# A change to a kernel

A Trainium2 kernel in raw Bass. Each change is traced through the code before it is run; then its result is given, and at the end why.

## The inputs

From the reference program:

~~~python
D_MODEL = 1024
BATCH = 1
SEQ = 512
DEPTH = 1
DEC_BATCH = 8
DEC_SEQ = 1
PAST_LEN = 2048
PAGE_SIZE = 128
F32 = jnp.float32
EPS = 1e-6
N_META = 16
N_BRANCH = 4
BRANCH_W = D_MODEL // N_BRANCH
HA = 4
DVA = BRANCH_W // HA
DQA = DVA // 2
QBLK = 128
HB = 4
DKB = BRANCH_W // HB
DVB = BRANCH_W // HB
RET_CHUNK = 128
ROPE_BASE = 10000.0
WC = BRANCH_W
HC = 4
BWC = WC // HC
CONV_W = 4
LRU_C = 8.0
HD = 4
DVD = BRANCH_W // HD
DKD = DVD // 2
GLA_RANK = 16
GLA_TAU = 16.0
GLA_CHUNK = 16
N_GROUPS = 4
EXP_PER_GROUP = 4
N_EXPERTS = N_GROUPS * EXP_PER_GROUP
TOP_K_IN = 2
D_EXPERT = 256
SPLITS = (HA * 2 * DQA, HA * 2 * DQA, HA * DVA,
          HB * DKB, HB * DKB, HB * DVB, HB * DVB,
          WC, WC,
          HD * DKD, HD * DKD, HD * DVD, HD * DVD, GLA_RANK)
IN_W = sum(SPLITS)
kernel_name = 'hybrid_diffattn_retention_rglru_gla_hmoe_step'
~~~

The reference program's inputs, by name, type and shape:

~~~text
x_prompt: float32 [1, 512, 1024]
x_sample: float32 [8, 1, 1024]
cache_k_a: float32 [1, 160, 128, 4, 64]
cache_v_a: float32 [1, 160, 128, 4, 64]
state_ret: float32 [1, 8, 4, 64, 64]
state_lru_h: float32 [1, 8, 256]
state_lru_conv: float32 [1, 8, 3, 256]
state_gla: float32 [1, 8, 4, 32, 64]
page_table: int32 [8, 16]
meta: float32 [16, 1024]
norm1: float32 [1, 1024]
w_in: float32 [1, 1024, 3088]
qn: float32 [1, 32]
kn: float32 [1, 32]
lam: float32 [1, 4, 32]
an: float32 [1, 64]
rn: float32 [1, 64]
conv_w: float32 [1, 4, 256]
conv_b: float32 [1, 256]
lru_wa: float32 [1, 4, 64, 64]
lru_ba: float32 [1, 256]
lru_wx: float32 [1, 4, 64, 64]
lru_bx: float32 [1, 256]
lru_lam: float32 [1, 256]
gla_w2: float32 [1, 16, 128]
gla_b: float32 [1, 128]
gn: float32 [1, 64]
w_branch: float32 [1, 4, 256, 1024]
w_merge: float32 [1, 1024, 4096]
b_merge: float32 [1, 4096]
w_out: float32 [1, 1024, 1024]
norm2: float32 [1, 1024]
rg_w: float32 [1, 1024, 4]
rg_b: float32 [1, 4]
re_w: float32 [1, 1024, 16]
re_b: float32 [1, 16]
ex_w1: float32 [1, 16, 1024, 256]
ex_w3: float32 [1, 16, 1024, 256]
ex_w2: float32 [1, 16, 256, 1024]
~~~

## The kernel

This version passes the check below. Parts that the changes do not touch are left out, as marked.

~~~python
from contextlib import ExitStack
import concourse.bass as bass
from concourse import mybir
F32 = mybir.dt.float32
I32 = mybir.dt.int32
ALU = mybir.AluOpType
ACT = mybir.ActivationFunctionType
X = mybir.AxisListType.X
P = 128
DM = 1024
KT = DM // P
META, SEQ, DEC = 16, 512, 8
L = META + SEQ
T = L + DEC
HT = T // 2
N = SEQ + DEC
HN = N // 2
NB = 5
TAIL = L - 4 * P
H = 4
PAST, PAGE = 2048, 128
PAGES = PAST // PAGE
HALF = PAGES // 2
SLOTS = PAGES + 1
XT = L + 2 * DEC
NV = 2
# ... lines 27 to 32 stand in the diff
EPS = 1e-6
LAM0 = 0.8 - 0.6
NEG = -1.0e30
C_ID, C_PERM, C_B32, C_B64, C_ONE = 0, 128, 256, 384, 512
# ... lines 37 to 40 left out
C_MASK = C_DT + H * L
C_DEC = C_MASK + 144
# ... lines 43 to 49 stand in the diff
V_WA = V_ST + 64
V_WX = V_WA + 256
# ... lines 52 to 55 left out
PROJ = (["AQ0", "AQ1", "AK0", "AK1", "V0", "V1", "V2", "V3", "AMS0", "AMS1", "AMS2", "AMS3",
# ... lines 57 to 67 left out
N_IN = len(CHUNKS)
MERGES = [f"G{n}{m}" for n in "BC" for m in range(KT)] + [f"GD{m}" for m in range(KT)] + [f"GA{m}" for m in range(KT)]
# ... lines 70 to 76 stand in the diff
        def sem(name):
            return ctx.enter_context(nc.semaphore(name))
        def scratch(name, shape):
            return nc.dram_tensor(name, shape, F32, kind="Internal").ap()
# ... lines 81 to 87 stand in the diff
        ring = sb("ring", RING * WCH)
        sgd = sb("sgd", KT * N)
        qk = sb("qk", 8 * T)
        bg, cg, dr = sb("bg", 2 * T), sb("cg", 2 * T), sb("dr", 2 * T)
        cx = sb("cx", 2 * (L + 3))
        dqk = sb("dqk", 2 * XT)
        dv = sb("dv", 2 * XT)
        ea = sb("ea", NV * XT)
        vtok = sb("vtok", NB * 512)
        br = sb("br", 8 * N)
        kv = sb("kv", SLOTS * 256)
        tmp = sb("tmp", 4288)
        qb = sb("qb", 2144)
        sgt = sb("sgt", 2 * N)
# ... lines 102 to 107 stand in the diff
        def vv(at, n=1, rows=slice(0, P)):
            return vec[rows, at:at + n]
        def view(t, off, *dims):
            n = 1
            for d in dims:
                n *= d
            a = t[:, off:off + n]
            if len(dims) == 1:
                return a
            names = "abcd"[:len(dims)]
            return a.rearrange(f"p ({' '.join(names)}) -> p {' '.join(names)}", **dict(zip(names[1:], dims[1:])))
        ident = cc(C_ID, P)
        xnv, xraw = view(xn, 0, KT, T), view(tmp, 0, KT, T)
        tT = view(xn, 0, KT, N)
        aqk, bqk = view(qk, 0, 4, T), view(qk, 4 * T, 4, T)
        acc = view(qk, 0, KT, N)
# ... lines 124 to 134 left out
        asq, arr = view(tmp, 0, 4, T), view(tmp, 4 * T, 4, T)
# ... lines 136 to 150 left out
        sc = small[:, 136:200]
# ... lines 152 to 157 left out
        qk8 = sgt[0:DEC, 0:512]
        vb = view(tmp, 0, 2, NV, XT)
# ... lines 160 to 174 stand in the diff
        x_sq, x_used = sem("x_sq"), sem("x_used")
        xms, xsd, xn_ok = sem("xms"), sem("xsd"), sem("xn_ok")
        pj, pj_free = sem("pj"), sem("pj_free")
        a_sq, a_ok = sem("a_sq"), sem("a_ok")
        t8, t8_ev, s_qk, s_v = sem("t8"), sem("t8_ev"), sem("s_qk"), sem("s_v")
        sco, smx, sexp, scomb = sem("sco"), sem("smx"), sem("sexp"), sem("scomb")
        swt, swt_ev, sav, sav_ev = sem("swt"), sem("swt_ev"), sem("sav"), sem("sav_ev")
        rot_ok, conv_ok = sem("rot_ok"), sem("conv_ok")
        at_s, at_w, at_o, ob_ev = sem("at_s"), sem("at_w"), sem("at_o"), sem("ob_ev")
        kt_t, kd_ok, st_mm, st_ev = sem("kt_t"), sem("kd_ok"), sem("st_mm"), sem("st_ev")
        rs_ok, ro_mm, b_raw = sem("rs_ok"), sem("ro_mm"), sem("b_raw")
        b_cen, b_sq, br_ok = sem("b_cen"), sem("b_sq"), sem("br_ok")
        c_par, c_act, c_q, c_ok, c_out = sem("c_par"), sem("c_act"), sem("c_q"), sem("c_ok"), sem("c_out")
        mg, mg_used = sem("mg"), sem("mg_used")
        kv_ld = [sem("kv_ld0"), sem("kv_ld1")]
        k_used, v_used = sem("k_used"), sem("v_used")
        s_mx, s_mxt, s_mx1, s_mxm, s_sub, s_exp, s_sum, s_tot, s_w = [sem(f"smp{i}") for i in range(9)]
        s_av, a_raw, a_osq = sem("s_av"), sem("a_raw"), sem("a_osq")
        la_z, la_e, la_m, dg_in, s_dv = sem("la_z"), sem("la_e"), sem("la_m"), sem("dg_in"), sem("s_dv")
        vb_ld = [sem("vb_ld0"), sem("vb_ld1")]
# ... lines 195 to 209 stand in the diff
            def __call__(self, ins):
                self.n += 1
                ins.then_inc(self.s, 1)
# ... lines 213 to 215 left out
        def fold(a, w):
            return a.rearrange("p (a b) -> p a b", a=2)
        POOL_OUTS = 4
        @block.sync
        def _(sp):
            def reader_done(c):
                name = CH[c]
                if name in MERGES and name[1] != "D":
                    sp.wait_ge(pj, AT["P" + name[1:]] + 1)
# ... lines 225 to 231 stand in the diff
                name = CH[c]
                if c >= RING:
                    reader_done(c - RING)
                if name in CHUNKS:
                    src, n = w_in[c], 1024
                elif name in MERGES:
                    src, n = w_mg[c - N_IN], 1280
                elif name.startswith("DP"):
                    src, n = w_dp[int(name[2])], 1024
                else:
                    src, n = w_out[int(name[2])], 1024
# ... lines 243 to 319 left out
            while c < len(CH):
# ... lines 321 to 355 stand in the diff
                pe.wait_ge(w_ld[c % RING], 16 * (c // RING + 1))
            def wsl(c, k, n=P):
                s = c % RING * WCH
                return ring[:, s + k * P:s + k * P + n]
            def free(t):
                if t >= 2:
                    pe.wait_ge(pj_free, t - 1)
# ... lines 363 to 603 left out
            for m in range(KT):
# ... lines 605 to 607 left out
                if m == 0:
                    pe.wait_ge(br_ok, 3)
# ... lines 610 to 613 left out
            stat("DOS", cc(C_B32, P), [osq[:, t, :] for t in range(2)], HN)
            pe.wait_ge(br_ok, 4)
# ... lines 616 to 681 stand in the diff
            act.dma_start(cst[:, :], const_d).then_inc(ld_c, 16)
            act.dma_start(vec[:, :], vec_d).then_inc(ld_v, 16)
            act.wait_ge(ld_x, 16)
            for k in range(KT):
                if k >= 2:
                    act.wait_ge(xms, k - 1)
                act.activation(view(kv, (k % 2) * T, T), xraw[:, k, :], ACT.Square).then_inc(x_sq, 1)
            act.wait_ge(ld_c, 16)
            act.wait_ge(ld_v, 16)
            eps = cc(C_EPS)
# ... lines 692 to 867 left out
            for g in range(2):
                act.activation(osq[:, g, :], brv[:, 6 + g, :], ACT.Square).then_inc(d_sq, 1)
            copy("DOS", osd[:, 0, :], HN, ACT.Sqrt, bias=eps, scale=0.5)
            for m in range(KT):
                i = 3 * KT + m
                act.wait_ge(mg_used, i - 1)
# ... lines 874 to 900 stand in the diff
            tt, ts, stt = dve.tensor_tensor, dve.tensor_scalar, dve.scalar_tensor_tensor
# ... lines 902 to 905 left out
            dve.tensor_reduce(sc[:, 1:3], lp, X, ALU.add).then_inc(par, 1)
# ... lines 907 to 950 left out
            def combine(s):
# ... lines 952 to 961 left out
                stt(prb[:, s % 2, 0, 0:n], prb[:, s % 2, 0, 0:n], r[:, 0:1], prb[:, s % 2, 1, 0:n], ALU.mult, ALU.subtract)\
                   .then_inc(scomb, 1)
# ... lines 964 to 969 stand in the diff
                dve.wait_ge(pj_free, AT[f"ROT{i}"] + 1)
                link(tt(rot[:, i % 2, :], rot[:, i % 2, :], cc(C_SIN, T), ALU.mult))
                link(tt(bqk[:, i, :], bqk[:, i, :], cc(C_COS, T), ALU.mult))
                tt(bqk[:, i, :], bqk[:, i, :], rot[:, i % 2, :], ALU.add).then_inc(rot_ok, 1)
            def conv(t):
                dve.wait_ge(pj_free, AT[f"CX{t}"] + 1)
# ... lines 976 to 1090 left out
            def a_norm():
                for t in range(2):
                    dve.wait_ge(pj_free, AT[f"AOS{t}"] + 1)
                    link(dve.reciprocal(osd[:, t, :], osd[:, t, :]))
                    ins = stt(brv[:, t, :], brv[:, t, :], sc[:, 22:23], osd[:, t, :], ALU.mult, ALU.mult)
# ... lines 1096 to 1100 left out
            dve.wait_ge(pj_free, AT["DOS"] + 1)
            link(dve.reciprocal(osd[:, 0, :], osd[:, 0, :]))
            for g in range(2):
# ... lines 1104 to 1118 stand in the diff
            link(tt(l_, ps[R, 6, 0:NB * 32].rearrange("p (b n) -> p b n", b=NB)[:, :, 0:20],
                    vec[R, V_RB:V_RB + 20].unsqueeze(1).to_broadcast([RB, NB, 20]), ALU.add))
            r = [rt[R, i, :, :] for i in range(20)]
            one = [rt[R, i, :, 0:1] for i in range(20)]
# ... lines 1123 to 1130 left out
            tt(r[0], gl, one[2].to_broadcast([RB, NB, 4]), ALU.subtract).then_inc(r1, 1)
            link(tt(r[3], gl, one[2].to_broadcast([RB, NB, 4]), ALU.is_equal))
            first_of(r[4], r[3], one[5])
# ... lines 1134 to 1140 stand in the diff
            link(dve.tensor_reduce(r[7], ge.rearrange("p b g e -> p b e g"), X, ALU.add))
# ... lines 1142 to 1146 left out
            tt(one[1], one[12], one[8], ALU.subtract).then_inc(r1, 1)
            link(tt(r[13], r[11], one[12].to_broadcast([RB, NB, 4]), ALU.is_equal))
            first_of(r[14], r[13], one[5])
            dve.wait_ge(r2, 2)
            link(ts(one[15], one[1], 1.0, None, ALU.add))
# ... lines 1152 to 1180 stand in the diff
            pool.memset(cxv[:, :, 0:3], 0.0)
            pool.memset(dqv[:, L:XT:2], 0.0)
            pool.memset(dkv[:, L:XT:2], 1.0)
            pool.memset(dvv[:, :, L:XT:2], 0.0)
# ... lines 1185 to 1190 stand in the diff
            pool.dma_start(o["v"][0:4 * P, :].rearrange("(b p) c -> p b c", p=P), vt[:, 0:4, 0:256]).then_inc(outs, 16)
            pool.dma_start(o["v"][4 * P:T, :], vt[0:T - 4 * P, 4, 0:256]).then_inc(outs, 16)
            pool.wait_ge(la_e, NV)
            for i in range(NV):
                ins = pool.memset(ea[:, i * XT:i * XT + 1], 0.0)
            ins.then_inc(ea_ok, 1)
# ... lines 1197 to 1233 left out
            pool.wait_ge(g_st, GROUPS)
# ... lines 1235 to 1240 stand in the diff
    import numpy as np
# ... lines 1242 to 1250 left out
    pos = np.concatenate([np.arange(L), np.full(DEC, PAST)]).astype(np.float32)
# ... lines 1252 to 1261 left out
    for b in range(NB):
        for h in range(H):
            at = np.minimum(b * P + p, L - 1)
            c[:, C_DEC + b * H + h] = np.exp((L - 1 - at) * lgam[h])
    for t in range(2):
# ... lines 1267 to 1274 stand in the diff
    import concourse.bacc as bacc
# ... lines 1276 to 1285 left out
    w_in = np.concatenate([aq, ak, av, bv, bq, bk, bg_, cx_, cg_, dq, dk, dv_, dr_], 1)
    w_in = w_in.reshape(KT, P, N_IN, P).transpose(2, 1, 0, 3).reshape(N_IN, P, 1024)
# ... lines 1288 to 1290 left out
    wbt = wb.reshape(4, 2, P, KT, P).transpose(0, 3, 2, 1, 4)
# ... lines 1292 to 1303 stand in the diff
    v[:, V_N1:V_N1 + 8], v[:, V_N2:V_N2 + 8] = cols(a["norm1"][0]), cols(a["norm2"][0])
# ... lines 1305 to 1309 left out
    for at, name in ((V_CB, "conv_b"), (V_BA, "lru_ba"), (V_BX, "lru_bx"), (V_LL, "lru_lam")):
# ... lines 1311 to 1317 left out
    for at, name in ((V_WA, "lru_wa"), (V_WX, "lru_wx")):
# ... lines 1319 to 1327 left out
    vcache = a["cache_v_a"][0].reshape(-1, PAGE, 256)
# ... lines 1329 to 1335 stand in the diff
        arrays["in_" + name] = arr
        args.append(nc.dram_tensor("in_" + name, arr.shape, mybir.dt.from_np(arr.dtype), kind="ExternalInput").ap())
    o = {k: nc.dram_tensor("out_" + k, s, F32, kind="ExternalOutput").ap() for k, s in _OUT.items()}
# ... lines 1339 to 1345 stand in the diff
    g = r["gla"]
# ... lines 1347 to 1353 left out
    return tuple(np.ascontiguousarray(t) for t in outs)
~~~

## The check

Each version is built for the chip and then run in the instruction-level simulator with its race detector on. The run must end, and the outputs must be finite and agree with the reference within bounds. A version can fail by a data race, a semaphore race, a deadlock, NaN or inf, wrong values, a read of memory that it has not written, or a refusal by the build. The simulator fills memory that was never written with NaN and refuses most reads of bytes that still belong to an earlier tile. The race detector takes semaphore waits and drains, with what follows from them, as order. Queue order serves between TensorE's matmuls and transposes, except in the row-tile case below; on another engine it does not order a compute instruction's write after an earlier compute instruction's read, whatever the distance. It also counts as data races, when nothing orders them, two engines on one PSUM bank and 32-partition quadrant, reads included; two matmuls from different row tiles of one tiling mode into one bank and quadrant; and two Pool instructions in which different Q7 cores both read or both write the same 16 partitions, the cores being counted from each operand's start partition. A wait on an engine's compute instruction covers its earlier compute instructions. Most reads of SBUF or PSUM bytes last written under another tensor's name are refused, padding included.

## Change 1, to the kernel above

~~~diff
--- before.py
+++ after.py
@@ -27,6 +27,8 @@
 GROUPS = 64 // NV
 NE = 16
 PAIRS = NE // 2
+OVER = 8
+ROWS = (NE + OVER) * P
 RB = N // NB
 WCH = 1280
 RING = 6
@@ -43,7 +45,9 @@
 C_GAM = C_DEC + NB * H
 C_NEW = C_GAM + 2
 C_EPS = C_NEW + 1
-C_W = C_EPS + 1
+C_LT = C_EPS + 1
+C_IO = C_LT + P
+C_W = C_IO + 16
 V_N1, V_N2, V_QN, V_KN, V_AN, V_RN, V_GN = 0, 8, 16, 17, 18, 19, 20
 V_CW, V_CB, V_BA, V_BX, V_LL, V_GB, V_BM, V_RB = 22, 30, 32, 34, 36, 38, 39, 71
 V_LAM, V_ST = 91, 219
@@ -70,7 +74,7 @@
 BR = {"A": 0, "B": 2, "C": 4, "D": 6}
 CH = CHUNKS + MERGES + ["DP0", "DP1"] + [f"WO{m}" for m in range(KT)]
 CAT = {name: i for i, name in enumerate(CH)}
-def program(nc, w_in, w_mg, w_dp, w_out, w_ex, xT_d, const_d, vec_d, ret0_d, gla0_d, kc, vc, pt, o):
+def program(nc, w_in, w_mg, w_dp, w_out, w_13, w_2, x_d, n2_d, xT_d, const_d, vec_d, ret0_d, gla0_d, kc, vc, pt, o):
     with ExitStack() as ctx:
         def sb(name, cols, dt=F32):
             return ctx.enter_context(nc.sbuf_tensor(name, [P, cols], dt))
@@ -81,7 +85,8 @@
         scr_qk = scratch("scr_qk", (DEC, 512))
         scr_v = scratch("scr_v", (DEC, 512))
         scr_dv = scratch("scr_dv", (256, XT))
-        scr_gate = scratch("scr_gate", (NE, N))
+        scr_x = scratch("scr_x", (ROWS, DM))
+        scr_y = scratch("scr_y", (ROWS, DM))
         cst = sb("cst", C_W)
         vec = sb("vec", V_W)
         xn = sb("xn", KT * T)
@@ -102,6 +107,7 @@
         g0 = sb("g0", 512)
         small = sb("small", 200)
         pts = ctx.enter_context(nc.sbuf_tensor("pts", [1, DEC * PAGES], I32))
+        itab = ctx.enter_context(nc.sbuf_tensor("itab", [P, 10 + OVER + 1], I32))
         ps = ctx.enter_context(nc.psum_tensor("ps", [P, 8, 512], F32))
         def cc(at, n=1, rows=slice(0, P)):
             return cst[rows, at:at + n]
@@ -160,15 +166,27 @@
         pbv = view(tmp, 2 * NV * XT, 2, NV, L)
         dg = view(sgd, 0, 2, T)
         das = sgt[0:16, 0:T]
-        hres = view(tmp, 0, KT, N)
-        sq = view(br, 0, KT, N)
-        hh = view(br, 0, 4, N)
-        gbc = view(br, 4 * N, 2, N)
-        si, rstd = view(sgd, 0, 2, N), view(sgd, 2 * N, N)
-        lg = view(sgd, 3 * N, NB, 20)
-        gate = view(sgd, 3 * N + 100, NB, NE)
-        rt = view(sgd, 3 * N + 180, 20, NB, 4)
-        gT = sgt[0:NE, 0:N]
+        hres = [view(tmp, b * DM, DM)[0:RB] for b in range(4)] + [bg[0:RB, 0:DM]]
+        tk = [view(xn, b * DM, DM)[0:RB] for b in range(4)] + [cg[0:RB, 0:DM]]
+        tT = view(qk, 0, KT, N)
+        n2row = dqk[0:RB, 0:DM]
+        lg = view(ea, 0, NB, 20)
+        rt = view(ea, 100, 20, NB, 4)
+        f1, f2, sel, pos = [view(dr, 80 * i, NB, 4, 4) for i in range(4)]
+        tot = view(dr, 320, NB, NE)
+        ecnt, eov, eend, edel = [view(dr, 400 + 16 * i, NE) for i in range(4)]
+        ecmp = view(dr, 464, OVER, NE)
+        pos_f, tab_f = view(dr, 600, 10), view(dr, 610, OVER + 1)
+        w13b = [view(kv, 0, KT, 512), view(br, 0, KT, 512)]
+        w2b = [view(sgd, 0, 2, DM), view(sgd, 2048, 2, DM)]
+        xe = [view(ring, DM * i, DM) for i in range(2)]
+        xeT = [view(ring, 2 * DM + DM * i, KT, P) for i in range(2)]
+        yb = [view(ring, 4 * DM + DM * i, 2, 512) for i in range(2)]
+        si = [view(ring, 6 * DM + 256 * i, 256) for i in range(2)]
+        hm = [view(ring, 6 * DM + 512 + 256 * i, 256) for i in range(2)]
+        hT = [view(cx, 256 * i, 2, P) for i in range(2)]
+        y1 = [view(kv, b * DM, DM)[0:RB] for b in range(4)] + [view(xn, 0, DM)[0:RB]]
+        y2 = [view(br, b * DM, DM)[0:RB] for b in range(4)] + [view(xn, DM, DM)[0:RB]]
         w_ld = [sem(f"w_ld{i}") for i in range(RING)]
         ld_x, ld_c, ld_v, ld_pt, ld_g0 = sem("ld_x"), sem("ld_c"), sem("ld_v"), sem("ld_pt"), sem("ld_g0")
         ld_rs, ld_q = sem("ld_rs"), sem("ld_q")
@@ -195,15 +213,25 @@
         vb_s0, g_scan, g_st, g_p, g_mm = sem("vb_s0"), sem("g_scan"), sem("g_st"), sem("g_p"), sem("g_mm")
         d_raw, d_sq = sem("d_raw"), sem("d_sq")
         wo, wo_free, ld_x2 = sem("wo"), sem("wo_free"), sem("ld_x2")
-        h_sq, n2, n2_sd, t_ok = sem("h_sq"), sem("n2"), sem("n2_sd"), sem("t_ok")
-        lgm, r1, r2, g_ok, g_t, g_ev = sem("lgm"), sem("r1"), sem("r2"), sem("g_ok"), sem("g_t"), sem("g_ev")
-        s_gate, gb_ld = sem("s_gate"), sem("gb_ld")
-        e_h1, e_s, e_h3, e_t, e_h, e_y, e_acc = [sem(f"e_{k}") for k in ("h1", "s", "h3", "t", "h", "y", "acc")]
+        wo_rd = [sem("wo_rd0"), sem("wo_rd1")]
+        ld_n2, h_sq, n2_sd, t_ok = sem("ld_n2"), sem("h_sq"), sem("n2_sd"), sem("t_ok")
+        tt_t, tt_a, tt_d, lgm = sem("tt_t"), sem("tt_a"), sem("tt_d"), sem("lgm")
+        r1, r2, sel_ok, rank_ok, idx_ok = sem("r1"), sem("r2"), sem("sel_ok"), sem("rank_ok"), sem("idx_ok")
+        zero_ok, zeroed, xs_ok = sem("zero_ok"), sem("zeroed"), sem("xs_ok")
+        m_w13, m_w2 = [sem("m_w13_0"), sem("m_w13_1")], [sem("m_w2_0"), sem("m_w2_1")]
+        m_xe, m_yst = [sem("m_xe0"), sem("m_xe1")], [sem("m_yst0"), sem("m_yst1")]
+        m_t, m_tev, m_h1, m_si, m_h = sem("m_t"), sem("m_tev"), sem("m_h1"), sem("m_si"), sem("m_h")
+        m_ht, m_htev, m_y, m_ya, m_yd = sem("m_ht"), sem("m_htev"), sem("m_y"), sem("m_ya"), sem("m_yd")
+        o_go, o_ld, o_t, o_tev, o_h1 = sem("o_go"), sem("o_ld"), sem("o_t"), sem("o_tev"), sem("o_h1")
+        o_si, o_h, o_ht, o_htev, o_y, o_ya, o_yd, o_st = [sem(f"o_{k}") for k in ("si", "h", "ht", "htev", "y", "ya", "yd", "st")]
+        yg, y_ok = sem("yg"), sem("y_ok")
         dch, ach, pch, outs = sem("dch"), sem("ach"), sem("pch"), sem("outs")
         y_out = sem("y_out")
         kv0, ea_ok, rst_out, rs_out = sem("kv0"), sem("ea_ok"), sem("rst_out"), sem("rs_out")
         k_out, par, lam_e, c_st, d_sd = sem("k_out"), sem("par"), sem("lam_e"), sem("c_st"), sem("d_sd")
         block = ctx.enter_context(nc.Block())
+        def on_rows(idx):
+            return bass.IndirectOffsetOnAxis(ap=idx, axis=0)
         class Chain:
             def __init__(self, eng, s):
                 self.eng, self.s, self.n = eng, s, 0
@@ -225,7 +253,7 @@
                 elif name.startswith("DP"):
                     sp.wait_ge(pj, AT[f"PD{4 * int(name[2]) + 3}"] + 1)
                 elif name.startswith("WO"):
-                    sp.wait_ge(wo, int(name[2]) + 1)
+                    sp.wait_ge(wo_rd[int(name[2])], 1)
                 else:
                     sp.wait_ge(pj, AT[name] + 1)
             def chunk(c):
@@ -321,35 +349,44 @@
                 chunk(c)
                 c += 1
             sp.wait_ge(g_mm, GROUPS)
-            sp.dma_start(hres, xT_d[:, :, META:T]).then_inc(ld_x2, 16)
-            def expert(p, q):
-                s = q % RING
-                src = w_ex[p, q] if isinstance(p, int) else w_ex[bass.ds(p, 1), q, :, :].rearrange("a p n -> (a p) n")
-                sp.dma_start(ring[:, s * WCH:s * WCH + 1024], src).then_inc(w_ld[s], 16)
-            def second_half(p):
-                for q in range(6, 12):
-                    sp.wait_ge(e_h3 if q % 2 else e_h1, p * 4 + (q - 6) // 2 + 1)
-                    expert(p, q)
-            for q in range(6):
-                sp.wait_ge(wo, q + 3)
-                expert(0, q)
-            with sp.Fori(0, PAIRS - 1) as p:
-                second_half(p)
-                sp.wait_ge(s_gate, 16)
-                sp.dma_start(gbc, scr_gate[bass.ds(p * 2, 2), :].partition_broadcast(P)).then_inc(gb_ld, 16)
-                for q in range(6):
-                    if q < 2:
-                        sp.wait_ge(e_h3 if q % 2 else e_h1, p * 4 + 4)
-                    else:
-                        sp.wait_ge(e_y, p * KT + 2 * q - 2)
-                    expert(p + 1, q)
-            second_half(PAIRS - 1)
-            sp.wait_ge(e_h, 4 * (PAIRS - 1))
-            sp.dma_start(gbc, scr_gate[2 * PAIRS - 2:2 * PAIRS, :].partition_broadcast(P)).then_inc(gb_ld, 16)
-            for m in range(KT):
-                sp.wait_ge(e_acc, KT * (PAIRS - 1) + m + 1)
-                sp.dma_start(o["y"][:, m, :], hres[:, m, :]).then_inc(y_out, 16)
-            sp.wait_ge(y_out, 16 * KT)
+            for b in range(NB):
+                sp.dma_start(hres[b], x_d[b * RB:(b + 1) * RB, :]).then_inc(ld_x2, 16)
+            sp.dma_start(n2row, n2_d.partition_broadcast(RB).rearrange("p a n -> p (a n)")).then_inc(ld_n2, 16)
+            sp.wait_ge(br_ok, 4)
+            sp.dma_start(w13b[0], w_13[0]).then_inc(m_w13[0], 16)
+            sp.wait_ge(pj, len(PROJ))
+            sp.dma_start(w13b[1], w_13[1]).then_inc(m_w13[1], 16)
+            sp.wait_ge(mg_used, 4 * KT)
+            for i in range(2):
+                sp.dma_start(w2b[i], w_2[i]).then_inc(m_w2[i], 16)
+            sp.wait_ge(xs_ok, 16 * 2 * NB)
+            for i in range(2):
+                sp.dma_start(xe[i], scr_x[i * P:(i + 1) * P, :]).then_inc(m_xe[i], 16)
+            with sp.Fori(1, PAIRS) as q:
+                for s in range(2):
+                    i = q * 2 + s
+                    sp.wait_ge(m_h1, i - 1)
+                    sp.dma_start(w13b[s], w_13[bass.ds(i, 1), :, :, :].rearrange("a p k n -> (a p) k n")).then_inc(m_w13[s], 16)
+                    sp.wait_ge(m_t, i - 1)
+                    sp.dma_start(xe[s], scr_x[bass.ds(i * P, P), :]).then_inc(m_xe[s], 16)
+                    sp.wait_ge(m_y, i - 1)
+                    sp.dma_start(w2b[s], w_2[bass.ds(i, 1), :, :, :].rearrange("a p k n -> (a p) k n")).then_inc(m_w2[s], 16)
+            sp.wait_ge(idx_ok, 1)
+            n_over = sp.value_load(itab[0:1, 10 + OVER:11 + OVER], min_val=0, max_val=OVER)
+            with sp.If(n_over > 0):
+                sp.wait_ge(m_h1, NE)
+                sp.wait_ge(m_y, NE)
+                sp.wait_ge(m_t, NE)
+                with sp.Fori(0, n_over) as i:
+                    sp.wait_ge(o_go, i + 1)
+                    e = sp.value_load(itab[0:1, bass.ds(i + 10, 1)], min_val=0, max_val=NE - 1)
+                    sp.dma_start(w13b[0], w_13[bass.ds(e, 1), :, :, :].rearrange("a p k n -> (a p) k n")).then_inc(o_ld, 16)
+                    sp.dma_start(w2b[0], w_2[bass.ds(e, 1), :, :, :].rearrange("a p k n -> (a p) k n")).then_inc(o_ld, 16)
+                    sp.dma_start(xe[0], scr_x[bass.ds(i * P + NE * P, P), :]).then_inc(o_ld, 16)
+            for b in range(NB):
+                sp.wait_ge(y_ok, b + 1)
+                sp.dma_start(o["y"][b * RB:(b + 1) * RB, :], hres[b]).then_inc(y_out, 16)
+            sp.wait_ge(y_out, 16 * NB)
         @block.tensor
         def _(pe):
             def loaded(c):
@@ -616,66 +653,115 @@
             for m in range(KT):
                 branch_tile("D", m)
             pe.wait_ge(mg_used, 4 * KT)
-            for m in range(KT):
-                c = CAT[f"WO{m}"]
+            pe.wait_ge(pj_free, len(PROJ))
+            for c8 in range(8):
+                half, kp = c8 // 4, c8 % 4
+                c = CAT[f"WO{c8}"]
                 loaded(c)
-                if m == 0:
-                    pe.wait_ge(pj_free, len(PROJ))
-                if m >= 4:
-                    pe.wait_ge(wo_free, m - 3)
-                for h in range(2):
-                    for k in range(KT):
-                        mm = pe.matmul(ps[:, 2 * (m % 4) + h, 0:HN], wsl(c, k), acc[:, k, h * HN:(h + 1) * HN],
-                                       start=(k == 0), stop=(k == KT - 1))
-                mm.then_inc(wo, 1)
-            pe.wait_ge(wo_free, KT)
-            for m in range(KT):
-                pe.wait_ge(h_sq, m + 1)
-                for h in range(2):
-                    mm = pe.matmul(ps[:, h, 0:HN], cc(C_ONE, P), sq[:, m, h * HN:(h + 1) * HN],
-                                   start=(m == 0), stop=(m == KT - 1))
-            mm.then_inc(n2, 1)
-            pe.wait_ge(t_ok, KT)
+                for kk in range(2):
+                    k = 2 * kp + kk
+                    for b in range(NB):
+                        if k == 0 and half and b >= 3:
+                            pe.wait_ge(wo_free, b - 2)
+                        s0 = c % RING * WCH + kk * 512
+                        mm = pe.matmul(ps[0:RB, (half * NB + b) % 8, :], acc[:, k, b * RB:(b + 1) * RB],
+                                       ring[:, s0:s0 + 512], start=(k == 0), stop=(k == KT - 1))
+                        if k == KT - 1:
+                            mm.then_inc(wo, 1)
+                if c8 < len(CH) - RING - CAT["WO0"]:
+                    mm.then_inc(wo_rd[c8], 1)
+            pe.wait_ge(wo_free, 2 * NB)
             for b in range(NB):
+                pe.wait_ge(t_ok, b + 1)
+                if b >= 2:
+                    pe.wait_ge(tt_a, b - 1)
+                    pe.wait_ge(tt_d, b - 1)
+                for k in range(KT):
+                    mm = pe.transpose(ps[:, 2 * (b % 2) + k // 4, (k % 4) * P:(k % 4) * P + RB], tk[b][:, k * P:(k + 1) * P],
+                                      cst[0:RB, C_ID:C_ID + RB])
+                mm.then_inc(tt_t, 1)
+            for b in range(NB):
+                pe.wait_ge(tt_a, b + 1)
+                pe.wait_ge(tt_d, b + 1)
                 for k in range(KT):
                     mm = pe.matmul(ps[0:RB, 6, b * 32:b * 32 + 20], tT[:, k, b * RB:(b + 1) * RB],
                                    vv(V_RW + 20 * k, 20), start=(k == 0), stop=(k == KT - 1))
             mm.then_inc(lgm, 1)
-            def pair_of_experts(p, first=False):
-                def chunk_loaded(q):
-                    pe.wait_ge(w_ld[q % RING], 16 * (len(CH) // RING + q // RING + 1) + p * 32)
-                for ef in range(4):
-                    for three in range(2):
-                        q = 2 * ef + three
-                        chunk_loaded(q)
-                        pe.wait_ge(e_t if three else e_s, p * 4 + ef)
-                        for h in range(2):
-                            for k in range(KT):
-                                s = q % RING * WCH + k * P
-                                mm = pe.matmul(ps[:, 2 * three + h, 0:HN], ring[:, s:s + P], tT[:, k, h * HN:(h + 1) * HN],
-                                               start=(k == 0), stop=(k == KT - 1))
-                        mm.then_inc(e_h3 if three else e_h1, 1)
-                if first:
-                    pe.wait_ge(g_ok, 1)
-                    for b in range(NB):
-                        mm = pe.transpose(ps[0:NE, 4 + b // 4, (b % 4) * RB:(b % 4 + 1) * RB], gate[0:RB, b, :],
-                                          cst[0:RB, C_ID:C_ID + RB])
-                    mm.then_inc(g_t, 1)
-                    pe.wait_ge(g_ev, 1)
-                pe.wait_ge(e_h, p * 4 + 4)
-                for m in range(KT):
-                    chunk_loaded(8 + m // 2)
-                    if m >= 2:
-                        pe.wait_ge(e_acc, p * KT + m - 1)
-                    for h in range(2):
-                        for k in range(4):
-                            s = (8 + m // 2) % RING * WCH + ((m % 2) * 4 + k) * P
-                            mm = pe.matmul(ps[:, 4 + 2 * (m % 2) + h, 0:HN], ring[:, s:s + P],
-                                           hh[:, k, h * HN:(h + 1) * HN], start=(k == 0), stop=(k == 3))
-                    mm.then_inc(e_y, 1)
-            pair_of_experts(0, first=True)
-            with pe.Fori(1, PAIRS) as p:
-                pair_of_experts(p)
+            pe.wait_ge(sel_ok, 1)
+            selm = sel[0:RB].rearrange("p b g e -> p (b g e)")
+            pe.matmul(ps[0:RB, 4, 0:NB * NE], cst[0:RB, C_LT:C_LT + RB], selm, start=True, stop=True)
+            pe.matmul(ps[:, 5, 0:NB * NE], cst[0:RB, C_ONE:C_ONE + P], selm, start=True, stop=True).then_inc(rank_ok, 1)
+            def rows_T(s):
+                for k in range(KT):
+                    mm = pe.transpose(ps[:, k // 4, (k % 4) * P:(k % 4 + 1) * P], xe[s][:, k * P:(k + 1) * P], ident)
+                return mm
+            def hidden(s):
+                for k in range(KT):
+                    mm = pe.matmul(ps[:, 2 + s, :], xeT[s][:, k, :], w13b[s][:, k, :], start=(k == 0), stop=(k == KT - 1))
+                return mm
+            def hidden_T(s):
+                for f in range(2):
+                    mm = pe.transpose(ps[:, 4 + s, f * P:(f + 1) * P], hm[s][:, f * P:(f + 1) * P], ident)
+                return mm
+            def outputs(s):
+                for n in range(2):
+                    for f in range(2):
+                        mm = pe.matmul(ps[:, 6 + n, :], hT[s][:, f, :], w2b[s][:, f, n * 512:(n + 1) * 512],
+                                       start=(f == 0), stop=(f == 1))
+                return mm
+            def step(q, s, last=False):
+                i, o_ = q * 2 + s, 1 - s
+                def end_h():
+                    pe.wait_ge(m_h, i)
+                    hidden_T(o_).then_inc(m_ht, 1)
+                def end_y():
+                    pe.wait_ge(m_htev, i)
+                    pe.wait_ge(m_w2[o_], q * 16 + 16 * s)
+                    if not (isinstance(i, int) and i < 2):
+                        pe.wait_ge(m_ya, i - 1)
+                        pe.wait_ge(m_yd, i - 1)
+                    outputs(o_).then_inc(m_y, 1)
+                first = isinstance(i, int) and i == 0
+                if not first:
+                    end_h()
+                pe.wait_ge(m_tev, i + 1)
+                pe.wait_ge(m_w13[s], q * 16 + 16)
+                hidden(s).then_inc(m_h1, 1)
+                if not last:
+                    pe.wait_ge(m_xe[o_], q * 16 + 16 * s + 16)
+                    rows_T(o_).then_inc(m_t, 1)
+                if not first:
+                    end_y()
+            pe.wait_ge(m_xe[0], 16)
+            rows_T(0).then_inc(m_t, 1)
+            step(0, 0)
+            step(0, 1)
+            with pe.Fori(1, PAIRS - 1) as q:
+                step(q, 0)
+                step(q, 1)
+            step(PAIRS - 1, 0)
+            step(PAIRS - 1, 1, last=True)
+            pe.wait_ge(m_h, NE)
+            hidden_T(1).then_inc(m_ht, 1)
+            pe.wait_ge(m_htev, NE)
+            pe.wait_ge(m_w2[1], 16 * PAIRS)
+            pe.wait_ge(m_ya, NE - 1)
+            pe.wait_ge(m_yd, NE - 1)
+            outputs(1).then_inc(m_y, 1)
+            pe.wait_ge(idx_ok, 1)
+            n_over = pe.value_load(itab[0:1, 10 + OVER:11 + OVER], min_val=0, max_val=OVER)
+            with pe.If(n_over > 0):
+                pe.wait_ge(m_ya, NE)
+                pe.wait_ge(m_yd, NE)
+                with pe.Fori(0, n_over) as i:
+                    pe.wait_ge(o_ld, i * 48 + 48)
+                    rows_T(0).then_inc(o_t, 1)
+                    pe.wait_ge(o_tev, i + 1)
+                    hidden(0).then_inc(o_h1, 1)
+                    pe.wait_ge(o_h, i + 1)
+                    hidden_T(0).then_inc(o_ht, 1)
+                    pe.wait_ge(o_htev, i + 1)
+                    outputs(0).then_inc(o_y, 1)
         @block.scalar
         def _(act):
             link = Chain(act, ach)
@@ -874,27 +960,66 @@
                 copy(f"PD{m}", ptv[:, i % 2, :], HN)
                 act.wait_ge(pj_free, AT[f"PD{m}"] + 1)
                 act.sem_inc(mg, 1)
-            for m in range(KT):
-                act.wait_ge(wo_free, m + 1)
-                act.activation(sq[:, m, :], hres[:, m, :], ACT.Square).then_inc(h_sq, 1)
-            act.wait_ge(n2, 1)
-            act.activation(fold(rstd, HN), ps[:, 0:2, 0:HN], ACT.Sqrt, bias=eps, scale=1.0 / DM).then_inc(n2_sd, 1)
+            for b in range(NB):
+                act.wait_ge(wo_free, NB + b + 1)
+                if b:
+                    act.wait_ge(h_sq, b)
+                act.activation(sgt[0:RB, 0:DM], hres[b], ACT.Square, accum_out=sc[0:RB, 40 + b:41 + b]).then_inc(h_sq, 1)
+            act.wait_ge(h_sq, NB)
+            act.activation(sc[0:RB, 45:50], sc[0:RB, 40:45], ACT.Sqrt, bias=cst[0:RB, C_EPS:C_EPS + 1], scale=1.0 / DM)\
+               .then_inc(n2_sd, 1)
+            for b in range(NB):
+                act.wait_ge(tt_t, b + 1)
+                act.activation(tT[:, 0:4, b * RB:(b + 1) * RB],
+                               ps[:, 2 * (b % 2), :].rearrange("p (k n) -> p k n", n=P)[:, :, 0:RB], ACT.Copy).then_inc(tt_a, 1)
             act.wait_ge(r1, 1)
             act.activation(rt[0:RB, 0, :, :], rt[0:RB, 0, :, :], ACT.Exp).then_inc(r2, 1)
             act.wait_ge(r1, 2)
             act.activation(rt[0:RB, 1, :, 0:1], rt[0:RB, 1, :, 0:1], ACT.Exp).then_inc(r2, 1)
-            def silus(p):
-                for ef in range(4):
-                    act.wait_ge(e_h1, p * 4 + ef + 1)
-                    act.activation(fold(si[:, ef % 2, :], HN), ps[:, 0:2, 0:HN], ACT.Silu).then_inc(e_s, 1)
-            silus(0)
-            act.wait_ge(g_t, 1)
-            act.activation(gT[:, 0:4 * RB], ps[0:NE, 4, 0:4 * RB], ACT.Copy)
-            act.activation(gT[:, 4 * RB:N], ps[0:NE, 5, 0:RB], ACT.Copy).then_inc(g_ev, 1)
-            act.wait_ge(g_ev, 1)
-            act.dma_start(scr_gate[:, :], gT).then_inc(s_gate, 16)
-            with act.Fori(1, PAIRS) as p:
-                silus(p)
+            def rows_copy(s):
+                return act.activation(xeT[s].rearrange("p (a k) n -> p a (k n)", a=2), ps[:, 0:2, :], ACT.Copy)
+            def silu(s):
+                return act.activation(si[s], ps[:, 2 + s, 0:256], ACT.Silu)
+            def out_copy(s):
+                return act.activation(yb[s][:, 0, :], ps[:, 6, :], ACT.Copy)
+            def step(q, s, last=False):
+                i, o_ = q * 2 + s, 1 - s
+                act.wait_ge(m_h1, i + 1)
+                silu(s).then_inc(m_si, 1)
+                if not last:
+                    act.wait_ge(m_t, i + 2)
+                    rows_copy(o_).then_inc(m_tev, 1)
+                if isinstance(i, int) and i == 0:
+                    return
+                act.wait_ge(m_y, i)
+                if not (isinstance(i, int) and i < 3):
+                    act.wait_ge(m_yst[o_], q * 16 - (16 if s == 0 else 0))
+                out_copy(o_).then_inc(m_ya, 1)
+            act.wait_ge(m_t, 1)
+            rows_copy(0).then_inc(m_tev, 1)
+            step(0, 0)
+            step(0, 1)
+            step(1, 0)
+            step(1, 1)
+            with act.Fori(2, PAIRS - 1) as q:
+                step(q, 0)
+                step(q, 1)
+            step(PAIRS - 1, 0)
+            step(PAIRS - 1, 1, last=True)
+            act.wait_ge(m_y, NE)
+            act.wait_ge(m_yst[1], 16 * (PAIRS - 1))
+            out_copy(1).then_inc(m_ya, 1)
+            act.wait_ge(idx_ok, 1)
+            n_over = act.value_load(itab[0:1, 10 + OVER:11 + OVER], min_val=0, max_val=OVER)
+            with act.If(n_over > 0):
+                act.wait_ge(m_yst[0], 16 * PAIRS)
+                with act.Fori(0, n_over) as i:
+                    act.wait_ge(o_t, i + 1)
+                    rows_copy(0).then_inc(o_tev, 1)
+                    act.wait_ge(o_h1, i + 1)
+                    silu(0).then_inc(o_si, 1)
+                    act.wait_ge(o_y, i + 1)
+                    out_copy(0).then_inc(o_ya, 1)
         @block.vector
         def _(dve):
             link = Chain(dve, dch)
@@ -964,6 +1089,8 @@
             def av_copy(s):
                 h, i = s // 4, s % 4
                 dve.wait_ge(sav, s + 1)
+                if s == 0:
+                    dve.wait_ge(zeroed, 16 * (NE + OVER))
                 r = slice(64 * (h % 2), 64 * (h % 2) + 64)
                 dve.tensor_copy(brv[r, h // 2, P * i:P * (i + 1)], ps[r, 7, 384:512]).then_inc(sav_ev, 1)
             def rotate(i):
@@ -1104,15 +1231,21 @@
                 link(stt(brv[:, 6 + g, :], brv[:, 6 + g, :], vv(V_GN + g), osd[:, 0, :], ALU.mult, ALU.mult))
                 ins = tt(brv[:, 6 + g, :], brv[:, 6 + g, :], drv[:, g, META:T], ALU.mult)
             ins.then_inc(br_ok, 1)
-            dve.wait_ge(ld_x2, 16)
-            for m in range(KT):
-                dve.wait_ge(wo, m + 1)
-                b = 2 * (m % 4)
-                tt(fold(hres[:, m, :], HN), fold(hres[:, m, :], HN), ps[:, b:b + 2, 0:HN], ALU.add).then_inc(wo_free, 1)
+            dve.wait_ge(ld_x2, 16 * NB)
+            for half in range(2):
+                for b in range(NB):
+                    dve.wait_ge(wo, half * NB + b + 1)
+                    hb = hres[b][:, half * 512:half * 512 + 512]
+                    tt(hb, hb, ps[0:RB, (half * NB + b) % 8, :], ALU.add).then_inc(wo_free, 1)
             dve.wait_ge(n2_sd, 1)
-            link(dve.reciprocal(rstd, rstd))
-            for m in range(KT):
-                stt(tT[:, m, :], hres[:, m, :], vv(V_N2 + m), rstd, ALU.mult, ALU.mult).then_inc(t_ok, 1)
+            dve.wait_ge(ld_n2, 16)
+            link(dve.reciprocal(sc[0:RB, 45:50], sc[0:RB, 45:50]))
+            for b in range(NB):
+                stt(tk[b], hres[b], sc[0:RB, 45 + b:46 + b], n2row, ALU.mult, ALU.mult).then_inc(t_ok, 1)
+            for b in range(NB):
+                dve.wait_ge(tt_t, b + 1)
+                dve.tensor_copy(tT[:, 4:8, b * RB:(b + 1) * RB],
+                                ps[:, 2 * (b % 2) + 1, :].rearrange("p (k n) -> p k n", n=P)[:, :, 0:RB]).then_inc(tt_d, 1)
             dve.wait_ge(lgm, 1)
             R = slice(0, RB)
             l_ = lg[R, :, :]
@@ -1134,7 +1267,7 @@
             dve.wait_ge(r2, 1)
             link(dve.tensor_reduce(one[6], r[0], X, ALU.add))
             link(dve.reciprocal(one[6], one[6]))
-            ge = gate[R, :, :].rearrange("p b (g e) -> p b g e", g=4)
+            ge = f1[R]
             for b in range(NB):
                 ins = tt(ge[:, b, :, :], le[:, b, :, :], r[4][:, b, :].unsqueeze(2).to_broadcast([RB, 4, 4]), ALU.mult)
             link(ins)
@@ -1152,29 +1285,88 @@
             link(dve.reciprocal(one[15], one[15]))
             link(tt(one[15], one[15], one[6], ALU.mult))
             link(tt(one[16], one[15], one[1], ALU.mult))
-            link(tt(r[17], r[10], one[15].to_broadcast([RB, NB, 4]), ALU.mult))
-            link(tt(r[18], r[14], one[16].to_broadcast([RB, NB, 4]), ALU.mult))
-            link(tt(r[17], r[17], r[18], ALU.add))
+            for fx, oh in ((f1, r[10]), (f2, r[14])):
+                for b in range(NB):
+                    ins = tt(fx[R][:, b, :, :], oh[:, b, :].unsqueeze(1).to_broadcast([RB, 4, 4]),
+                             r[4][:, b, :].unsqueeze(2).to_broadcast([RB, 4, 4]), ALU.mult)
+                link(ins)
+            fl = [v[R].rearrange("p b g e -> p b (g e)") for v in (f1, f2, sel, pos)]
+            tt(fl[2], fl[0], fl[1], ALU.add).then_inc(sel_ok, 1)
+            dve.wait_ge(rank_ok, 1)
+            link(dve.tensor_copy(fl[3], ps[R, 4, 0:NB * NE].rearrange("p (b e) -> p b e", b=NB)))
+            link(dve.tensor_copy(tot, ps[:, 5, 0:NB * NE].rearrange("p (b e) -> p b e", b=NB)))
+            link(dve.tensor_copy(ecnt, tot[:, 0, :]))
+            for b in range(1, NB):
+                link(tt(fl[3][:, b, :], fl[3][:, b, :], ecnt[R], ALU.add))
+                link(tt(ecnt, ecnt, tot[:, b, :], ALU.add))
+            link(ts(eov, ecnt, float(P), None, ALU.is_gt))
+            for n in range(2, NB):
+                link(stt(eov, ecnt, float(n * P), eov, ALU.is_gt, ALU.add))
+            link(ts(edel, eov, 1.0, None, ALU.mult))
+            link(dve.tensor_tensor_scan(eend, cst[:, C_ONE:C_ONE + NE], edel, 0.0, ALU.mult, ALU.add))
+            link(tt(edel, eend, eov, ALU.subtract))
+            io = cst[:, C_IO:C_IO + NE]
+            link(tt(edel, edel, io, ALU.subtract))
+            link(ts(edel, edel, float(P), float((NE - 1) * P), ALU.mult, ALU.add))
             for b in range(NB):
-                ins = tt(ge[:, b, :, :], r[17][:, b, :].unsqueeze(1).to_broadcast([RB, 4, 4]),
-                         r[4][:, b, :].unsqueeze(2).to_broadcast([RB, 4, 4]), ALU.mult)
-            ins.then_inc(g_ok, 1)
-            with dve.Fori(0, PAIRS) as p:
-                for ef in range(4):
-                    dve.wait_ge(e_s, p * 4 + ef + 1)
-                    dve.wait_ge(e_h3, p * 4 + ef + 1)
-                    tt(fold(hh[:, ef, :], HN), fold(si[:, ef % 2, :], HN), ps[:, 2:4, 0:HN], ALU.mult).then_inc(e_t, 1)
-                    if ef == 3:
-                        dve.wait_ge(gb_ld, p * 16 + 16)
-                        for f in range(4):
-                            dve.wait_ge(e_t, p * 4 + f + 1)
-                            tt(hh[:, f, :], hh[:, f, :], gbc[:, f // 2, :], ALU.mult).then_inc(e_h, 1)
-                for m in range(KT):
-                    dve.wait_ge(e_y, p * KT + m + 1)
-                    b = 4 + 2 * (m % 2)
-                    if m == 0:
-                        dve.wait_ge(wo_free, KT)
-                    tt(fold(hres[:, m, :], HN), fold(hres[:, m, :], HN), ps[:, b:b + 2, 0:HN], ALU.add).then_inc(e_acc, 1)
+                link(stt(fl[2][:, b, :], fl[3][:, b, :], float(P), edel[R], ALU.is_ge, ALU.mult))
+                link(tt(fl[3][:, b, :], fl[3][:, b, :], fl[2][:, b, :], ALU.add))
+                link(stt(fl[3][:, b, :], io[R], float(P), fl[3][:, b, :], ALU.mult, ALU.add))
+            for n in range(2):
+                link(tt(fl[n], fl[n], fl[3], ALU.mult))
+                link(dve.tensor_reduce(pos_f[R, 5 * n:5 * n + 5], fl[n], X, ALU.add))
+            link(tt(ecmp, eend.unsqueeze(1).to_broadcast([P, OVER, NE]),
+                    io[:, 0:OVER].unsqueeze(2).to_broadcast([P, OVER, NE]), ALU.is_le))
+            link(dve.tensor_reduce(tab_f[:, 0:OVER], ecmp, X, ALU.add))
+            link(ts(tab_f[:, 0:OVER], tab_f[:, 0:OVER], float(NE - 1), None, ALU.min))
+            link(dve.tensor_copy(tab_f[:, OVER:OVER + 1], eend[:, NE - 1:NE]))
+            link(dve.tensor_copy(itab[R, 0:10], pos_f[R, :]))
+            dve.tensor_copy(itab[:, 10:11 + OVER], tab_f).then_inc(idx_ok, 1)
+            def h_mult(s):
+                return tt(hm[s], si[s], ps[:, 2 + s, 256:512], ALU.mult)
+            def hT_copy(s):
+                return dve.tensor_copy(hT[s].rearrange("p f n -> p (f n)"), ps[:, 4 + s, 0:256])
+            def out_copy(s):
+                return dve.tensor_copy(yb[s][:, 1, :], ps[:, 7, :])
+            def step(q, s):
+                i, o_ = q * 2 + s, 1 - s
+                if not (isinstance(i, int) and i == 0):
+                    dve.wait_ge(m_ht, i)
+                    hT_copy(o_).then_inc(m_htev, 1)
+                dve.wait_ge(m_si, i + 1)
+                h_mult(s).then_inc(m_h, 1)
+                if isinstance(i, int) and i == 0:
+                    return
+                dve.wait_ge(m_y, i)
+                if not (isinstance(i, int) and i < 3):
+                    dve.wait_ge(m_yst[o_], q * 16 - (16 if s == 0 else 0))
+                out_copy(o_).then_inc(m_yd, 1)
+            step(0, 0)
+            step(0, 1)
+            step(1, 0)
+            step(1, 1)
+            with dve.Fori(2, PAIRS) as q:
+                step(q, 0)
+                step(q, 1)
+            dve.wait_ge(m_ht, NE)
+            hT_copy(1).then_inc(m_htev, 1)
+            dve.wait_ge(m_y, NE)
+            dve.wait_ge(m_yst[1], 16 * (PAIRS - 1))
+            out_copy(1).then_inc(m_yd, 1)
+            n_over = dve.value_load(itab[0:1, 10 + OVER:11 + OVER], min_val=0, max_val=OVER)
+            with dve.If(n_over > 0):
+                dve.wait_ge(m_yst[0], 16 * PAIRS)
+                with dve.Fori(0, n_over) as i:
+                    dve.wait_ge(o_si, i + 1)
+                    h_mult(0).then_inc(o_h, 1)
+                    dve.wait_ge(o_ht, i + 1)
+                    hT_copy(0).then_inc(o_htev, 1)
+                    dve.wait_ge(o_y, i + 1)
+                    out_copy(0).then_inc(o_yd, 1)
+            for b in range(NB):
+                dve.wait_ge(yg, 32 * (b + 1))
+                link(stt(hres[b], y1[b], one[15][:, b, :], hres[b], ALU.mult, ALU.add))
+                stt(hres[b], y2[b], one[16][:, b, :], hres[b], ALU.mult, ALU.add).then_inc(y_ok, 1)
         @block.gpsimd
         def _(pool):
             link = Chain(pool, pch)
@@ -1185,6 +1377,11 @@
             for i in range(NV):
                 pool.memset(ea[:, i * XT + L:(i + 1) * XT:2], 0.0)
             pool.memset(kvb[1][:, HALF, :], 0.0).then_inc(kv0, 1)
+            zero = br[:, 0:DM]
+            pool.memset(zero, 0.0).then_inc(zero_ok, 1)
+            pool.wait_ge(zero_ok, 1)
+            for i in range(NE + OVER):
+                pool.dma_start(scr_x[i * P:(i + 1) * P, :], zero).then_inc(zeroed, 16)
             pool.wait_ge(a_ok, 4)
             pool.dma_start(o["k"], aqk[:, 2:4, :]).then_inc(k_out, 16)
             pool.wait_ge(s_v, 16)
@@ -1235,6 +1432,38 @@
             pool.dma_start(o["gla"], gst).then_inc(outs, 16)
             for m in range(KT):
                 merge(3 * KT + m, "D", m)
+            pool.wait_ge(idx_ok, 1)
+            pool.wait_ge(zeroed, 16 * (NE + OVER))
+            for n in range(2):
+                for b in range(NB):
+                    at = 5 * n + b
+                    pool.indirect_dma_start(out=scr_x, out_offset=on_rows(itab[0:RB, at:at + 1]),
+                                            in_=tk[b], in_offset=None).then_inc(xs_ok, 16)
+            def store(q, s):
+                i = q * 2 + s
+                pool.wait_ge(m_ya, i + 1)
+                pool.wait_ge(m_yd, i + 1)
+                dst = scr_y[i * P:(i + 1) * P, :] if isinstance(i, int) else scr_y[bass.ds(i * P, P), :]
+                pool.dma_start(dst, yb[s].rearrange("p a n -> p (a n)")).then_inc(m_yst[s], 16)
+            with pool.Fori(0, PAIRS) as q:
+                store(q, 0)
+                store(q, 1)
+            for s in range(2):
+                pool.wait_ge(m_yst[s], 16 * PAIRS)
+            n_over = pool.value_load(itab[0:1, 10 + OVER:11 + OVER], min_val=0, max_val=OVER)
+            with pool.If(n_over > 0):
+                pool.sem_inc(o_go, 1)
+                with pool.Fori(0, n_over) as i:
+                    pool.wait_ge(o_ya, i + 1)
+                    pool.wait_ge(o_yd, i + 1)
+                    pool.dma_start(scr_y[bass.ds(i * P + NE * P, P), :], yb[0].rearrange("p a n -> p (a n)")).then_inc(o_st, 16)
+                    pool.wait_ge(o_st, i * 16 + 16)
+                    pool.sem_inc(o_go, 1)
+            for b in range(NB):
+                for n, dst in ((0, y1[b]), (1, y2[b])):
+                    at = 5 * n + b
+                    pool.indirect_dma_start(out=dst, out_offset=None, in_=scr_y,
+                                            in_offset=on_rows(itab[0:RB, at:at + 1])).then_inc(yg, 16)
             for stored, n in ((k_out, 1), (rst_out, 1), (rs_out, 1), (outs, POOL_OUTS)):
                 pool.wait_ge(stored, 16 * n)
 def constants():
@@ -1267,8 +1496,10 @@
         c[:, C_GAM + t] = np.exp(lgam[2 * t + p // 64])
     c[1:, C_NEW] = NEG
     c[:, C_EPS] = EPS
+    c[:, C_LT:C_LT + P] = p[:, None] < p[None]
+    c[:, C_IO:C_IO + NE] = np.arange(NE)
     return c
-_OUT = {"y": (P, KT, N), "k": (P, 2, T), "v": (T, 256), "ret_p": (64, H, 64), "ret_s": (P, 2, DEC, 64),
+_OUT = {"y": (N, DM), "k": (P, 2, T), "v": (T, 256), "ret_p": (64, H, 64), "ret_s": (P, 2, DEC, 64),
         "c": (P, 2, 36), "gla": (P, 1 + DEC, 64)}
 def kernel(**inputs):
     import numpy as np
@@ -1292,12 +1523,9 @@
     both = np.concatenate([wm.reshape(4, KT, P, 1024), wbt.reshape(4, KT, P, 256)], 3)
     w_mg = np.concatenate([both["ABCD".index(n)] for n in "BCDA"])
     w_dp = wbt[3].reshape(2, 4, P, 256).transpose(0, 2, 1, 3).reshape(2, P, 1024)
-    w_out = a["w_out"][0].reshape(KT, P, KT, P).transpose(2, 1, 0, 3).reshape(KT, P, 1024)
-    w1 = a["ex_w1"][0].reshape(NE, KT, P, 2, P).transpose(0, 3, 2, 1, 4).reshape(NE, 2, P, 1024)
-    w3 = a["ex_w3"][0].reshape(NE, KT, P, 2, P).transpose(0, 3, 2, 1, 4).reshape(NE, 2, P, 1024)
-    w13 = np.stack([w1, w3], 2).reshape(PAIRS, 8, P, 1024)
-    w2 = a["ex_w2"][0].reshape(PAIRS, 4, P, 4, 2, P).transpose(0, 3, 2, 4, 1, 5).reshape(PAIRS, 4, P, 1024)
-    w_ex = np.concatenate([w13, w2], 1)
+    w_out = a["w_out"][0].reshape(4, 2, P, 2, 512).transpose(3, 0, 2, 1, 4).reshape(8, P, 1024)
+    w_13 = np.concatenate([a["ex_w1"][0].reshape(NE, KT, P, 256), a["ex_w3"][0].reshape(NE, KT, P, 256)], 3).transpose(0, 2, 1, 3)
+    w_2 = a["ex_w2"][0].reshape(NE, 2, P, DM).transpose(0, 2, 1, 3)
     x = np.concatenate([a["meta"], a["x_prompt"][0], a["x_sample"][:, 0]], 0)
     xT = x.T.reshape(KT, P, T).transpose(1, 0, 2)
     v = np.zeros((P, V_W), np.float32)
@@ -1329,7 +1557,8 @@
     pt = a["page_table"].reshape(1, -1)
     nc = bacc.Bacc("TRN2", target_bir_lowering=False, num_devices=1)
     arrays, args = {}, []
-    for name, arr in (("w_in", w_in), ("w_mg", w_mg), ("w_dp", w_dp), ("w_out", w_out), ("w_ex", w_ex), ("xT", xT),
+    for name, arr in (("w_in", w_in), ("w_mg", w_mg), ("w_dp", w_dp), ("w_out", w_out), ("w_13", w_13), ("w_2", w_2),
+                      ("x", x[META:]), ("n2", a["norm2"]), ("xT", xT),
                       ("const", constants()), ("vec", v), ("ret0", ret0), ("gla0", gla0), ("kc", kcache),
                       ("vc", vcache), ("pt", pt)):
         arr = np.ascontiguousarray(arr)
@@ -1339,7 +1568,7 @@
     program(nc, *args, o)
     res = run(nc, [arrays], core_ids=[0]).results[0]
     r = {k: np.asarray(res["out_" + k]).reshape(s) for k, s in _OUT.items()}
-    y = r["y"].transpose(2, 1, 0).reshape(N, DM)
+    y = r["y"]
     k = r["k"].transpose(2, 1, 0).reshape(T, H, 64)
     vv_ = r["v"].reshape(T, H, 64)
     c = r["c"].transpose(1, 0, 2).reshape(256, 36)
~~~

### Trace

1. Hunks in order.
   - Constants: OVER=8, ROWS=3072, and C_LT and C_IO (144 more columns of `cst`).
   - Scratch: `scr_x`, `scr_y`, `itab` [P,19].
   - Views: token-major `hres`, `tk`, the router in `ea` and `dr`, and expert buffers in `kv`, `br`, `sgd`, `ring`, `cx`.
   - Semaphores: about 45 added and 13 removed.
   - SP: `wo_rd`, the row loads, the expert loop, the overflow loop and the y stores.
   - PE: WO by half and pair, transposes in banks 0-3, logits in 6, ranks in 4 and 5, and the expert pipeline.
   - ACT: squares, copies, silu.
   - DVE: residual, routing positions, expert steps, final combine.
   - Pool: zeroing of `scr_x`, scatter, stores, gather on `yg`.
   - Host: layouts of `w_out`, `w_13`, `w_2`, `x`, `n2`, `y`.

2. Space and names. Growth is 576 bytes of `cst` and 76 of `itab`. The width before C_MASK is left out, so the total cannot be formed. Views fit:
   - `tk` and `hres` take 4096 of 4288.
   - `ecmp` ends at 592 and `tab_f` at 619 of 1072.
   - `hm` ends at 7168 of 7680.
   - `w13b` takes 4096 of 4352 and of 4160.
   
   The semaphore declarations total roughly 155.

3. WO weights. Slot reuse for chunk c needs `reader_done(c - 6)`, so only WO0 and WO1 are asked about. `c8 < len(CH) - RING - CAT["WO0"]` is c8 < 2, which matches two `wo_rd`. Host order (half, kp, P, kk, 512) matches c8 = 4*half+kp and `kk * 512`. Banks: half 0 uses 0..4, half 1 uses 5,6,7,0,1. Bank 0 at b=3 waits `wo_free` 1 and bank 1 at b=4 waits 2. Closed.

4. Could the early loads into `kv`, `br`, `bg`, `dqk` overtake old readers? SP first finishes `while c < len(CH)`. Its WO7 chunk waits `wo_rd[1]`, which PE posts after `mg_used` 4*KT and `pj_free` len(PROJ). Compute readers feeding the merges are therefore done. Output DMAs such as `gst` are waited only at the end, and the place of `gst` is left out, so that point stays open.

5. Zeroing. Pool writes `br[:, 0:DM]`, waits `zero_ok`, then issues 24 DMAs. DVE waits `zeroed` 16*24, the final total, before the first `av_copy`. Any other early alias of those columns lies in omitted lines.

6. Norm and logits.
   - ACT waits `wo_free` NB+b+1, so both halves of block b are in.
   - `sgt` rewrites wait `h_sq` b, and `n2_sd` follows all five.
   - Transposes at b=2 reuse banks 0 and 1 after `tt_a` 1 and `tt_d` 1.
   - ACT reads the even bank and DVE the odd one.
   - `n2_d` is [1,1024], broadcast to 104 rows.
   - `acc` is overwritten by `tT` only after all WO matmuls. Closed.

7. Positions. C_LT is p<j, so bank 4 is the exclusive rank. Bank 5 gives totals on 128 rows. Earlier blocks are added through `ecnt`. Overflow blocks are counted by count > 128, 256, 384, 512, enough for 520. Total overflow for 1040 assignments is at most 8 blocks. For rank 130, expert e, start t: e*128 + 130 + (t-e)*128 + 15*128 = 2048 + 128t + 2, the right row. `ecmp` counts ends <= i, giving the owner. All values are integers below 3072. Each DVE dependency goes through `link`. Closed.

8. Scatter. Pool waits `idx_ok` and `zeroed`, and issues ten scatters. Top-1 and top-2 differ by expert and ranks are unique, so rows are distinct. SP waits `xs_ok` 160, the total of ten. Whether the detector resolves indirect rows is unknown.

9. Expert pipeline, first trips. SP at q=1, s=0 has i=2: `m_h1` 1, load; `m_t` 1, load `xe[0]`; `m_y` 1. PE step 1 needs `m_xe[0]` 32, already issued, then posts `m_y` 1. No cycle. Middle trip q=4, s=1 (i=9): `m_w13[1]` 80 is the fifth load, `m_xe[0]` 96 the sixth, `m_w2[0]` 80 the fifth. `m_ya` 8 and `m_yd` 8 free banks 6 and 7 of tile 7. Last: `m_yst[1]` 112 covers seven slot-1 stores before the eighth. Could `m_yst[0]` mix two stores? Store n+1 needs `m_ya`, whose copy waited for store n. Closed, and likewise for `m_w13`, `m_xe`, `m_w2`.

10. Slots in the pipeline. `xeT[o_]` is rewritten after `m_h1` i+1. `si[s]` follows, through `m_h1`, PE's own wait on `m_h` i. `hm[s]` follows `m_ht` i. `hT[o_]` follows the earlier `m_y` wait. PSUM banks 2+s and 4+s follow `m_h` and `m_htev`. Closed.

11. Overflow. `o_ld` takes three DMAs per trip and is waited at i*48+48. The next trip's loads need `o_go`, posted after `o_st`. So each wait is a total of everything issued. Closed.

12. Gather. Pool issues ten indirect DMAs back to back, `.then_inc(yg, 16)`, with no wait between them. DVE waits `yg, 32 * (b + 1)`: 32 for b=0, while 160 may be arriving. Does queue order save this? The Trainium skill's DMA page says a completion is +1 from each of 16 engines that finish independently, and that two in-flight DMAs sharing one semaphore let a wait pass before the earlier one has landed. For b=0, 32 can be made of increments from the b=1 gathers while some of `y1[0]` or `y2[0]` has not landed. Nothing else orders `stt(hres[b], y1[b], ...)` after its own two gathers. Only the wait for 160 is a total. Not closed.

13. Are the gather destinations free? Pool waited `m_yst` 128 on both slots, and any `o_st`. That implies all PE reads of `kv` and `br`, and the scatters' reads of `xn` through `xs_ok`. Closed. `y_ok` is posted after each block's second `stt`, and the y stores are waited as a total.

14. Weighing. The arithmetic and the slot pipeline hold. The fault that stands on printed lines is `yg`: partial-count waits that different DMAs' increments can meet, reached on every run at the combine. Less sure are the detector's view of ten scatters into `scr_x`, and hidden aliases of `gst`, `br` or `kv`, which would be data races met earlier. The forecast is a semaphore race on `yg`, with a pass possible if the checker takes completions of one Pool queue as ordered.

Verdict before the run: it fails with a semaphore race (chance of passing: 34 in 100).

### Result

The version failed with a semaphore race.

~~~text
SemaphoreRace: DVE (I-8845) waits for semaphore $239 yg >= 32, which can be met by Pool (I-9265) (incremented it to 16), Pool (I-9268) (incremented it to 32) and also by Pool (I-9289) (incremented it to 144), Pool (I-9292) (incremented it to 160): on hardware the wait may pass after either.
~~~

## Trying a fix

Step 12 found this fault: DVE's `yg >= 32` on $239 can be met by Pool's early gathers (16, 32) or, out of order, by late ones (144, 160). A repair can wait only for the total, 32 * NB = 160, which needs no further semaphore.

~~~diff
--- before.py
+++ after.py
@@ -1364,6 +1364,6 @@
                     dve.wait_ge(o_y, i + 1)
                     out_copy(0).then_inc(o_yd, 1)
+            dve.wait_ge(yg, 32 * NB)
             for b in range(NB):
-                dve.wait_ge(yg, 32 * (b + 1))
                 link(stt(hres[b], y1[b], one[15][:, b, :], hres[b], ALU.mult, ALU.add))
                 stt(hres[b], y2[b], one[16][:, b, :], hres[b], ALU.mult, ALU.add).then_inc(y_ok, 1)
~~~

Ten gathers add 16 each, so 160 is reachable only when all ten have landed, and no partial count of `yg` remains. Pool's gathers wait for nothing that DVE posts in the combine, so no cycle arises. No semaphore is added, which matters because `yg` already has number 239. The other printed shared DMA counts are totals or wait for the previous transfer. The remaining risk is a fault hidden behind this one, in left-out aliases or the indirect rows. Chance of passing: 77 in 100.

The patched version passed the check.

The pass confirms that waiting for the total of 160 on `yg` removes the race; the patched version was not run on a chip. The patch cures the fault but adds more order than needed: block 0 now waits for the gathers of all five blocks, so the combine no longer overlaps them. A Pool wait on `yg` after each block's two gathers, with the old DVE waits kept, is another place to mend; it was not run.

## Why change 1 failed

A wait on a semaphore that several DMAs in flight share is sound only at their total, since a partial count does not say which data has landed. The message names increments of early and of late gathers that can meet the same wait, and step 12 gives the hardware reason. Before the change these lines had no gathers: DVE added expert outputs from PSUM under `e_y`, a count posted by TensorE.

On a chip. `stt(hres[b], y1[b], ...)` could read rows that a gather has not yet written, which for blocks 0 to 3 still hold expert weights in `kv` and `br`, and `y` would be wrong. Not run on a chip.

The trace in hindsight. The forecast before the run was right. Step 12 decided it, and it holds. The result settles step 14's doubt for these waits: the checker does not take the increments of the Pool queue's gathers on `yg` as ordered. The pass of the patched version also shows that neither the left-out aliases of `gst`, `br` and `kv` in steps 4 and 5 nor the indirect rows of step 8 make the check fail.

Step 2's count of roughly 155 semaphores is right, but there may be less room left under 256 than that count suggests. The message gives `yg` a number near the top of the 256, and 15 semaphores are declared after it. If numbers rise in the order of declaration, the last is 254, so four more for per-block counts would likely not fit without giving others up.

To carry over. When a change issues several DMAs back to back on one semaphore, check that every wait equals the full count of all DMAs that may have been issued on it by then. If a consumer wants partial progress, check that each group it waits for has its own semaphore, or that the next group is issued only after the last has landed.
